# A change to a kernel

A Trainium2 kernel in Tile. Each change is traced through the code before it is run; then its result is given, and at the end why.

## The inputs

From the reference program:

~~~python
D_MODEL = 1024
BATCH = 1
SEQ = 256
DEPTH = 2
HEAD_DIM = 64
A_HEADS = 4
IDX_HEADS = 8
IDX_DIM = 64
DSA_TOPK_MAX = 256
DSA_IDX_SCALE = (IDX_HEADS ** -0.5) * (IDX_DIM ** -0.5)
B_HEADS = 4
MOBA_BLOCK = 256
MOBA_TOPK = 3
MOBA_Q_CHUNK = 64
C_HEADS = 8
Q_BLOCK = 128
D_FF = 2816
ROPE_THETA = 10000.0
RMS_EPS = 1e-6
A_WIDTH = A_HEADS * HEAD_DIM
B_WIDTH = B_HEADS * HEAD_DIM
C_WIDTH = C_HEADS * HEAD_DIM
MIX_WIDTH = A_WIDTH + B_WIDTH + C_WIDTH
IN_SIZES = (A_WIDTH, HEAD_DIM, HEAD_DIM, IDX_HEADS * IDX_DIM, IDX_DIM, IDX_HEADS,
            B_WIDTH, B_WIDTH, B_WIDTH,
            C_WIDTH, C_WIDTH, C_WIDTH, C_HEADS, C_WIDTH)
IN_WIDTH = sum(IN_SIZES)
kernel_name = "hybrid_dsa_moba_fox_macaron"
_drawn_inputs = setup_inputs
def setup_inputs(seed: int = 0) -> dict:
    key = jax.random.key(seed)
    ks = jax.random.split(key, 24)
    def w(k, shape, fan_in):
        return jax.random.normal(k, shape, jnp.float32) * (fan_in ** -0.5)
    def gain(k, shape):
        return 1.0 + 0.05 * jax.random.normal(k, shape, jnp.float32)
    return {
        "x": jax.random.normal(ks[0], (BATCH, SEQ, D_MODEL), jnp.float32),
        "ffn1_norm": gain(ks[1], (DEPTH, D_MODEL)),
        "ffn1_w_gate": w(ks[2], (DEPTH, D_MODEL, D_FF), D_MODEL),
        "ffn1_w_up": w(ks[3], (DEPTH, D_MODEL, D_FF), D_MODEL),
        "ffn1_w_down": w(ks[4], (DEPTH, D_FF, D_MODEL), D_FF),
        "mix_norm": gain(ks[5], (DEPTH, D_MODEL)),
        "w_in": w(ks[6], (DEPTH, D_MODEL, IN_WIDTH), D_MODEL),
        "forget_bias": jax.random.uniform(ks[7], (DEPTH, C_HEADS), jnp.float32, 1.0, 4.0),
        "a_q_norm": gain(ks[8], (DEPTH, HEAD_DIM)),
        "a_k_norm": gain(ks[9], (DEPTH, HEAD_DIM)),
        "b_q_norm": gain(ks[10], (DEPTH, HEAD_DIM)),
        "b_k_norm": gain(ks[11], (DEPTH, HEAD_DIM)),
        "c_q_norm": gain(ks[12], (DEPTH, HEAD_DIM)),
        "c_k_norm": gain(ks[13], (DEPTH, HEAD_DIM)),
        "w_out": w(ks[14], (DEPTH, MIX_WIDTH, D_MODEL), MIX_WIDTH),
        "ffn2_norm": gain(ks[15], (DEPTH, D_MODEL)),
        "ffn2_w_gate": w(ks[16], (DEPTH, D_MODEL, D_FF), D_MODEL),
        "ffn2_w_up": w(ks[17], (DEPTH, D_MODEL, D_FF), D_MODEL),
        "ffn2_w_down": w(ks[18], (DEPTH, D_FF, D_MODEL), D_FF),
    }
def setup_inputs(seed=0):
    import zlib
    import numpy as np
    out = dict(_drawn_inputs(seed))
    spreads = {}
    factors = {'a_q_norm': 6.051,
     'a_k_norm': 5.381,
     'b_q_norm': 6.539,
     'b_k_norm': 7.018,
     'c_q_norm': 6.051,
     'c_k_norm': 5.632}
    for name, (base, spread) in spreads.items():
        noise = np.random.default_rng([zlib.crc32(name.encode()), seed]).standard_normal(out[name].shape)
        drawn = base * np.exp(spread * noise) if base else spread * noise
        out[name] = __import__('jax').numpy.asarray(drawn.astype(out[name].dtype))
    for name, factor in factors.items():
        out[name] = (out[name] * factor).astype(out[name].dtype)
    return out
~~~

## The kernel

This version passes the check below. Parts that the changes do not touch are left out, as marked.

~~~python
import itertools
from contextlib import ExitStack
import numpy as np
import concourse.bass as bass
import concourse.tile as tile
from concourse import mybir
from concourse._compat import with_exitstack
F32 = mybir.dt.float32
F32R = mybir.dt.float32r
I32 = mybir.dt.int32
AF = mybir.ActivationFunctionType
ALU = mybir.AluOpType
AX = mybir.AxisListType
PSUM = bass.MemoryType.PSUM
P = 128
S = 256
D = 1024
KT = D // P
DFF = 2816
NF = DFF // P
DEPTH = 2
HD = 64
TOPK = 64
EPS = 1e-6
NEG = -1e30
IDX_SCALE = (8 ** -0.5) * (64 ** -0.5)
RSQRT_MAGIC = 1597463007.0 - (1 << 22) - (1 << 30)
RAW_BUFS = 5
SPLIT_BUFS = 8
HID_BUFS = 6
DOWN_LAG = 4
OUT_TAIL = 3
HALVES_AHEAD = 2
WARM = 6
BRIDGE = 3
# ... lines 36 to 42 stand in the diff
    m10 d8 m11 d9 v7 e10 o3 f8 f9 e11 h h
    d10 d11 v9 o4 f10 f11
"""
B_TURN, A_ROPE, B_STEP, A_ROOT, A_TURN, SUMS_STEP = 18, 18, 20, 22, 27, 25.2
CHUNKS = [
    ("iq", [(384, 512, 0)]),
    ("ib", [(896, 328, 0), (3272, 8, 328)]),
    ("b", [(1224, 512, 0)]),
    ("a", [(0, 384, 0)]),
    ("ck", [(2248, 512, 0)]),
    ("cq", [(1736, 512, 0)]),
    ("cv", [(2760, 512, 0)]),
    ("cg", [(3280, 512, 0)]),
]
OUT_ORDER = [2, 3, 0, 1, 4, 5, 6, 7]
class Weights:
    def __init__(self, tc, raw_pool, split_pool):
        self.nc = tc.nc
        self.raw_pool, self.split_pool = raw_pool, split_pool
        self.raws, self.units = [], []
        self.raw_tiles, self.split_tiles, self.srcs = {}, {}, {}
# ... lines 64 to 66 left out
    def add_raw(self, shape, parts):
        self.raws.append((shape, parts))
        self.left.append(0)
        return len(self.raws) - 1
    def add_unit(self, raw, view, n, shape):
        self.units.append((raw, view, n, shape))
        self.left[raw] += 1
    def issue(self):
        while self.n_dma < len(self.raws) and self.n_dma < self.n_raw_done + RAW_BUFS:
            shape, parts = self.raws[self.n_dma]
            n = shape[0] * shape[1]
            t = self.raw_pool.tile([P, 2048], F32, name="raw", tag="raw")
            self.raw_tiles[self.n_dma] = t[:, :n].rearrange("p (a b) -> p a b", a=shape[0])
            if self.n_dma >= self.by_hand:
                for i in range(len(parts)):
                    self.load(self.n_dma, i)
            self.n_dma += 1
    def load(self, raw, i):
        at, src = self.raws[raw][1][i]
        self.nc.sync.dma_start(self.raw_tiles[raw][at], src)
    def pump(self, count=1, low=None):
        for _ in range(count):
# ... lines 89 to 94 left out
    def high_tiles(self):
        raw, view, n, shape = self.units[self.n_split]
        src = view(self.raw_tiles[raw])
        h = self.split_pool.tile([P, 1024], F32R, name="wh", tag="wh")
        l = self.split_pool.tile([P, 1024], F32R, name="wl", tag="wl")
        hv = h[:, :n].rearrange("p (a b) -> p a b", a=shape)
        lv = l[:, :n].rearrange("p (a b) -> p a b", a=shape)
        self.split_tiles[self.n_split] = (hv, lv)
        self.srcs[self.n_split] = src
        self.n_split += 1
        return src, hv, lv
    def high(self):
        src, hv, _ = self.high_tiles()
        self.nc.scalar.copy(hv, src)
    def low(self, engine=None):
        hv, lv = self.split_tiles[self.n_low]
        (engine or self.nc.vector).tensor_tensor(lv, self.srcs[self.n_low], hv.bitcast(F32), op=ALU.subtract)
        self.low_done()
    def low_done(self):
        del self.srcs[self.n_low]
# ... lines 115 to 120 left out
    def take(self):
        while self.n_low <= self.n_used:
            self.low()
        r = self.split_tiles.pop(self.n_used)
        self.n_used += 1
        return r
@with_exitstack
def kernel_body(ctx: ExitStack, tc: tile.TileContext, x, ffn1_norm, ffn1_w_gate, ffn1_w_up, ffn1_w_down,
                      mix_norm, w_in, forget_bias, a_q_norm, a_k_norm, b_q_norm, b_k_norm, c_q_norm, c_k_norm,
                      w_out, ffn2_norm, ffn2_w_gate, ffn2_w_up, ffn2_w_down, const, out):
    nc = tc.nc
    cp = ctx.enter_context(tc.tile_pool(name="cp", bufs=1))
    raw_pool = ctx.enter_context(tc.tile_pool(name="raw", bufs=RAW_BUFS))
    split_pool = ctx.enter_context(tc.tile_pool(name="split", bufs=SPLIT_BUFS))
    xp = ctx.enter_context(tc.tile_pool(name="xp", bufs=1))
    hp = ctx.enter_context(tc.tile_pool(name="hp", bufs=HID_BUFS))
    tp = ctx.enter_context(tc.tile_pool(name="tp", bufs=9))
# ... lines 138 to 148 stand in the diff
    cst = cp.tile([P, 644], F32, name="cst")
    ident = cp.tile([P, P], F32, name="ident")
    rows, more_rows = tmp(P)[:16], tmp(P)[:32]
    gT = cp.tile([P, 48], F32, name="gT")
    def load_gains(to, g, eng):
        eng.dma_start(to, g.rearrange("l (k p) -> (l k) p", p=P))
    def turn_gains():
        ps = bank("gu")
        T.transpose(ps[:, :16], rows, ident[:16, :16])
        V.tensor_copy(gT[:, 0:16], ps[:, :16])
    ones = cp.tile([P, P], F32, name="ones")
    G.memset(ones, 1.0)
    minus_half = cp.tile([P, 32], F32, name="minus_half")
    G.memset(minus_half, -0.5)
    G.affine_select(out=ident, in_=ones, pattern=[[-1, P]], compare_op=ALU.is_equal, fill=0.0, base=0,
                    channel_multiplier=1)
    def load_x(mp):
        cols = slice(256 * mp, 256 * mp + 256)
        nc.sync.dma_start(trunk[:, :, cols], x[0].rearrange("(t p) d -> p t d", p=P)[:, :, cols])
    load_x(0)
    load_gains(rows, ffn1_norm, nc.scalar)
    A.activation(tmp(P), ones, AF.Exp)
    def head_gains(l):
        gb = at.tile([P, 6, HD], F32, name="gb", tag="sg")
        for i, g in enumerate((a_q_norm, a_k_norm, b_q_norm, b_k_norm, c_q_norm, c_k_norm)):
            nc.sync.dma_start(gb[:, i], bass.AP(tensor=g.tensor, offset=g.offset + l * HD, ap=[[0, P], [1, HD]]))
        return gb
    W = Weights(tc, raw_pool, split_pool)
    def add_ffn(wg, wu, wd, first=False):
        gsrc, usrc, dsrc = (w.rearrange("(k p) c -> p k c", p=P) for w in (wg, wu, wd))
        rid = {}
        def half(kind, i):
            j = i // 2
            if (kind, j) not in rid:
                if kind == "d":
                    rid[kind, j] = W.add_raw((2, D), [(np.s_[:], dsrc[:, 2 * j:2 * j + 2, :])])
                else:
                    src = gsrc if kind == "g" else usrc
                    src = src[:, :, 256 * j:256 * j + 256]
# ... lines 188 to 211 left out
        for _, cols in CHUNKS:
# ... lines 213 to 235 left out
    for mp in range(2, 4):
        load_x(mp)
    for i in range(2):
        W.load(i, 2)
    load_gains(more_rows[0:16], mix_norm, nc.sync)
    load_gains(more_rows[16:32], ffn2_norm, nc.sync)
# ... lines 242 to 255 left out
    cqa = [at.tile([P, 8, HD], F32, name=f"cqa{t}", tag=f"cqa{t}") for t in range(2)]
    cka = [at.tile([P, 8, HD], F32, name=f"cka{t}", tag=f"cka{t}") for t in range(2)]
    va = [at.tile([P, 8, HD], F32, name=f"va{t}", tag=f"va{t}") for t in range(2)]
    head_of = cp.tile([P, 4, P], F32R, name="head_of")
    lf = at.tile([P, 2, 4, 32], F32, name="lf", tag="lf")
    vA = [at.tile([P, HD], F32, name=f"vA{t}", tag=f"vA{t}") for t in range(2)]
    vB = [at.tile([P, 4, HD], F32, name=f"vB{t}", tag=f"vB{t}") for t in range(2)]
    G.memset(lf, 0.0)
    def mm(o, l, r, start, stop):
        T.matmul(o, l, r, start=start, stop=stop, skip_group_check=True)
    def mm3(o, lhs, rhs, start, stop):
        mm(o, lhs[0], rhs[0], start, False)
        mm(o, lhs[0], rhs[1], False, False)
        mm(o, lhs[1], rhs[0], False, stop)
    def rsqrt(dst, src, per, n, tag):
        y = sm.tile([P, 32], F32, name="y_" + tag, tag="y_" + tag, bufs=1)[:, :n]
        V.tensor_scalar(dst, src, per, EPS, op0=ALU.mult, op1=ALU.add)
        G.tensor_tensor(y, dst, minus_half[:, :n], op=ALU.pow)
        return y
    class Norm:
        def __init__(self, which, l):
            self.col = 16 * which + 8 * l
# ... lines 278 to 301 stand in the diff
            A.activation(tmp(512), trunk[:, t, 512 * c:512 * c + 512], AF.Square,
                         accum_out=self.ss[:, 2 * c + t:2 * c + t + 1])
        def sums(self):
            a = sm.tile([P, 2], F32, name="msq", tag="msq")
# ... lines 306 to 320 stand in the diff
            start, stop)
    def residual(q, ps, factor, cols=slice(0, 512)):
        t, c = q % 2, q // 2
        d = trunk[:, t, 512 * c + cols.start:512 * c + cols.stop]
        V.scalar_tensor_tensor(d, ps, factor, d, op0=ALU.mult, op1=ALU.add)
        return d
    def ffn(norm, nxt, aside=None, first=False):
        hid = {}
        def down(k):
            w = W.take()
            for q in range(4):
                tokens(acc[q], q, hid[k], w, k == 0, False)
            del hid[k]
        def finish(ks):
            ws = [(k, W.take()) for k in ks]
            dst = out[0].rearrange("(t p) d -> p t d", p=P)
            for q in range(4):
                for c in ((0, 512),) if q < 3 else ((0, 256), (256, 512)):
                    c = slice(*c)
                    o = bank("gu")[:, :S] if c.start else acc[q][:, c]
                    if c.start:
                        residual(q, acc[q][:, c], 0.25, c)
                    for k, w in ws:
                        tokens(o, q, hid[k], w, c.start > 0 and k == ks[0], k == ks[-1], c)
                    d = residual(q, o, 0.25, c)
                    at = 512 * (q // 2) + c.start
                    nc.sync.dma_start(dst[:, q % 2, at:at + c.stop - c.start], d)
        class Pair:
            def __init__(self, ws=None):
                self.ws = ws or [[[v[:, k] for k in range(KT)] for v in W.take()] for _ in range(2)]
                self.ps = [bank("gu").rearrange("p (a b) -> p a b", a=2) for _ in range(2)]
            def wide(self, ks):
                for w, ps in zip(self.ws, self.ps):
                    for k in ks:
                        mm(ps, w[0][k], norm.x[:, k], k == 0, False)
            def narrow(self, ks):
                for w, ps in zip(self.ws, self.ps):
                    for k in ks:
                        mm(ps[:, 0], w[1][k], norm.h[:, k], False, k == KT - 1)
            def swapped(self, between):
                for w, ps in zip(self.ws, self.ps):
                    for k in range(KT):
                        mm(ps[:, 0], w[1][k], norm.h[:, k], k == 0, False)
# ... lines 364 to 368 left out
            def both(self, ks=range(KT)):
                self.wide(ks)
                self.narrow(ks)
                return self.ps
        def summed(ps):
            o = tmp(S)
            A.copy(o, ps[:, 1])
            V.tensor_tensor(o, ps[:, 0], o, op=ALU.add)
            return o
        def gated(t_):
            V.tensor_tensor(t_, t_, norm.rb, op=ALU.mult)
            th = tmp(S)
            A.activation(th, t_, AF.Tanh, scale=0.5)
            return t_, th
        def hidden(f, t_, th, u, pumps=1):
            late = f >= NF - 2
            V.tensor_tensor(t_, u, t_, op=ALU.mult)
            hh = hp.tile([P, S], F32R, name="hh", tag="hh")
            hl = hp.tile([P, S], F32R, name="hl", tag="hl")
            (V.tensor_copy if late else A.copy)(hh, t_)
            if not late:
                W.pump(pumps)
            V.tensor_tensor(hl, t_, hh.bitcast(F32), op=ALU.subtract)
            if late:
                W.pump(pumps)
            hid[f] = (hh, hl)
        def silu(t_, th):
            V.scalar_tensor_tensor(t_, th, 1.0, t_, op0=ALU.add, op1=ALU.mult)
            V.tensor_tensor(t_, t_, norm.rb, op=ALU.mult)
        def opening():
            low = [W.high_tiles() for _ in range(2)]
            p0, p1 = (Pair([[[v[:, k, f * P:(f + 1) * P] for k in range(4)] for v in (h, l)] for _, h, l in low])
                      for f in range(2))
            def split(i, m, high, E):
                src, h, l = low[i]
                ks = slice(2 * m, 2 * m + 2)
                high(h[:, ks], src[:, ks])
                E.tensor_tensor(l[:, ks], src[:, ks], h[:, ks].bitcast(F32), op=ALU.subtract)
            def wide(i, k):
                for p in (p0, p1):
                    mm(p.ps[i], p.ws[i][0][k], norm.x[:, k], k == 0, False)
# ... lines 410 to 452 stand in the diff
            src, h, _ = W.high_tiles()
            G.tensor_copy(h, src)
            W.high()
            W.low()
            W.low()
            squares(1)
            high = [W.take() for _ in range(2)]
            for f, p in enumerate((p0, p1)):
                for w, u in zip(p.ws, high):
                    for part, v in zip(w, u):
                        part.extend(v[:, k, f * P:(f + 1) * P] for k in range(4))
            return p0, p1
        lo, hi = range(KT // 2), range(KT // 2, KT)
        if first:
            p0, p1 = opening()
        else:
            p0, p1 = Pair(), Pair()
            p0.wide(lo)
            norm.half(1)
            p0.narrow(lo)
            p1.both(lo)
        W.pump()
        norm.sums()
        (g0, u0), (g1, u1) = p0.both(hi), p1.ps
        W.pump()
        g0, u0 = summed(g0), summed(u0)
        W.pump()
        p1.wide(hi)
        norm.broadcast(first)
        p1.narrow(hi)
        W.pump()
        t_, th = gated(g0)
# ... lines 485 to 488 left out
        acc = [bank("acc") for _ in range(4)]
# ... lines 490 to 531 left out
        ks = list(range(NF - DOWN_LAG, NF))
        return tail(acc, hid, ks, 0.25, nxt) if nxt else finish(ks)
    def tail(acc, rhs, ks, factor, make_norm, late=None):
# ... lines 535 to 559 left out
    def mixer_tables(l):
        gb = head_gains(l)
        for i in range(4):
# ... lines 563 to 567 left out
            G.tensor_tensor(tab[:, i, 0], cs[:, :, 0:64], gs, op=ALU.mult)
            G.tensor_tensor(tab[:, i, 1, :, 0:32], cs[:, :, 64:96], gs[:, :, 32:64], op=ALU.mult)
            G.tensor_tensor(tab[:, i, 1, :, 32:64], cs[:, :, 96:128], gs[:, :, 0:32], op=ALU.mult)
        G.tensor_tensor(gc, gb[:, 4], gb[:, 5], op=ALU.mult)
        G.tensor_scalar(gc, gc, HD ** -0.5, None, op0=ALU.mult)
    def mixer(l, norm, nxt):
        side, count = [], itertools.count()
        step = [0]
        def at_step(n, fn):
            side.append((n, next(count), fn))
# ... lines 578 to 584 left out
        def rope(x, ta, tb, E=G):
            n = x.shape[1]
            bc = lambda a: a[:, None, :].to_broadcast([P, n, a.shape[1]])
            b = tp.tile([P, S], F32, name="swapped", tag="swapped", bufs=2)
            b = heads(b[:, :n * HD], n)
            G.tensor_tensor(b[:, :, 0:32], x[:, :, 32:64], bc(tb[:, 0:32]), op=ALU.mult)
            G.tensor_tensor(b[:, :, 32:64], x[:, :, 0:32], bc(tb[:, 32:64]), op=ALU.mult)
            E.tensor_tensor(x, x, bc(ta), op=ALU.mult)
            E.tensor_tensor(x, x, b, op=ALU.add)
        def scale_heads(dst, x, rs):
            n = dst.shape[1]
            wide = x.to_broadcast([P, n, HD]) if x.shape[1] < n else x
            G.tensor_tensor(dst, wide, rs[:, :, None].to_broadcast([P, n, HD]), op=ALU.mult)
        def squares(ps, t, n):
            sq = tmp(64 * n)
            A.activation(sq, ps, AF.Square, scale=norm.r[:, t:t + 1])
            return heads(sq, n)
        def square_sums(ss, sq):
            V.tensor_reduce(ss, sq, axis=AX.X, op=ALU.add)
        def head_rs(ss, n, tag):
            return rsqrt(ss, ss, 1.0 / HD, n, tag)
        def minus(rs, n, tag):
            m = sm.tile([P, 32], F32, name="minus_" + tag, tag="minus_" + tag, bufs=1)[:, :n]
            G.tensor_scalar(m, rs, -1.0, None, op0=ALU.mult)
            return m
# ... lines 610 to 624 stand in the diff
                mm(b[:, cols], q[rows_], k[rows_], start, True)
        st = {}
        def post_iq(ps):
            rot = [[hp.tile([P, S], F32, name="iqr", tag="hl") for _ in range(2)] for t in range(2)]
            for t in range(2):
                for jj in range(2):
                    evac(rot[t][jj], ps[t][:, jj * S:(jj + 1) * S], t)
                    rope(heads(rot[t][jj], 4), cs[:, t, 0:64], cs[:, t, 64:128], V)
            def turn_iq(jj):
                if jj == 0:
                    st["iqT"] = at.tile([P, 4, S], F32, name="iqT", tag="kT")
                pairs_T(st["iqT"][:, 2 * jj:2 * jj + 2], [rot[t][jj] for t in range(2)])
            for jj in range(2):
                at_step(8 + jj, lambda jj=jj: turn_iq(jj))
        def post_ib(ps):
            ss = sm.tile([P, 2, 4], F32, name="ssbq", tag="ss")
            st["iw"] = at.tile([P, 2, 8], F32, name="iw", tag="iw")
# ... lines 642 to 644 left out
            rot = [hp.tile([P, S], F32, name="bqr", tag="hl") for _ in range(2)]
            ikd = [at.tile([P, 2, HD], F32, name=f"ikd{t}", tag=f"kd{t}") for t in range(2)]
# ... lines 647 to 649 left out
            for t in range(2):
                x = small[t][:, None, 0:64]
                rope(x, cs[:, t, 0:64], cs[:, t, 64:128], V)
                V.tensor_copy(ikd[t], x.to_broadcast([P, 2, HD]))
                V.tensor_tensor(fg[:, t], small[t][:, 72:80], fb[:, l], op=ALU.add)
                V.tensor_scalar(st["iw"][:, t], small[t][:, 64:72], IDX_SCALE, None, op0=ALU.mult)
            sq = []
            for t in range(2):
                evac(rot[t], ps[t][:, 72:328], t)
                sq.append(squares(ps[t][:, 72:328], t, 4))
                rope(heads(rot[t], 4), tab[:, 2, 0, t], tab[:, 2, 1, t])
            def bq_norm():
                for t in range(2):
                    square_sums(ss[:, t], sq[t])
                st["rb"] = minus(head_rs(ss.rearrange("p t h -> p (t h)"), 8, "bq"), 8, "b")
            at_step(9, bq_norm)
            def bq_turn():
                st["bqT"] = at.tile([P, 2, S], F32, name="bqT", tag="qs")
                pairs_T(st["bqT"], rot)
            at_step(B_TURN, bq_turn)
            def log_sigmoid():
                A.activation(la, fg, AF.Abs)
                A.activation(la, la, AF.Exp, scale=-1.0)
                A.activation(la, la, AF.Ln, bias=1.0)
                A.activation(small[0][:, 0:1], ones[:, 0:1], AF.Exp)
            at_step(SUMS_STEP - 3, log_sigmoid)
            def forget():
                for t in range(2):
                    V.scalar_tensor_tensor(lf[:, t, :, 0:8], fg[:, t, None, :].to_broadcast([P, 4, 8]), 0.0,
                                           la[:, t, None, :].to_broadcast([P, 4, 8]), op0=ALU.min, op1=ALU.subtract)
            at_step(SUMS_STEP - 2, forget)
            st["ikT"] = at.tile([P, 1, S], F32, name="ikT", tag="ikT")
            at_step(10, lambda: pairs_T(st["ikT"], [d.rearrange("p a b -> p (a b)") for d in ikd]))
            def index(t):
                n = P * (t + 1)
                per = 4 // (t + 1)
                bs = [[bank("acc") for _ in range(2)] for _ in range(t + 1)]
                for j in range(4):
                    i = j % per
                    products(bs[j // per], slice(i * n, (i + 1) * n), st["iqT"][:, j, t * P:(t + 1) * P],
                             st["ikT"][:, 0, :n], i == 0)
                sc = st["score"][t]
                for g, pair in enumerate(bs):
                    rl = [tmp(512) for _ in pair]
                    for r, b in zip(rl, pair):
                        A.activation(r, b, AF.Relu)
                    for i in range(per):
                        for e in range(2):
                            h = 2 * (g * per + i) + e
                            V.scalar_tensor_tensor(sc, rl[e][:, i * n:(i + 1) * n], st["iw"][:, t, h:h + 1],
                                                   st["cmask"][t] if h == 0 else sc, op0=ALU.mult, op1=ALU.add)
            def index_begin():
                st["score"] = [at.tile([P, P * (t + 1)], F32, name=f"score{t}", tag=f"score{t}") for t in range(2)]
                st["cmask"] = [causal[:, 0:P], causal[:, P:]]
# ... lines 704 to 706 left out
            def topk():
                m8 = [sm.tile([P, 8], F32, name="m8", tag="m8") for t in range(2)]
                for t in range(2):
                    V.max(out=m8[t], in_=st["score"][t])
                for t in range(2):
                    V.match_replace(out=st["score"][t], in_to_replace=m8[t], in_values=st["score"][t],
                                    imm_value=-3e38)
            def amask():
                am = at.tile([P, 3 * P], F32, name="amask", tag="amask")
                V.tensor_scalar(am[:, P:2 * P], st["score"][1][:, 0:P], -2e38, None, op0=ALU.is_gt)
                for t in range(2):
                    V.scalar_tensor_tensor(am[:, 2 * t * P:(2 * t + 1) * P], st["score"][t][:, t * P:(t + 1) * P],
                                           -2e38, future, op0=ALU.is_gt, op1=ALU.max)
                V.tensor_scalar(am, am, NEG, None, op0=ALU.mult)
                st["amask"] = am
# ... lines 722 to 724 left out
            def cumsum():
                b = bank("acc")[:, :S]
                mm(b, lf[:, 0].rearrange("p a b -> p (a b)"), tri, True, False)
                mm(b[:, P:], lf[:, 1].rearrange("p a b -> p (a b)"), tri[:, :P], False, True)
                fs = st["fs"] = at.tile([P, S], F32R, name="fs", tag="fs")
                A.activation(fs, b, AF.Copy, scale=-1.0)
# ... lines 731 to 735 left out
        def post_a(ps):
# ... lines 737 to 759 left out
            def a_turn():
                st["aqT"] = at.tile([P, 2, S], F32, name="aqT", tag="qs")
                st["akT"] = at.tile([P, 1, S], F32, name="akT", tag="ikT")
# ... lines 763 to 765 left out
        def post_b(ps):
# ... lines 767 to 781 left out
            def bk_turn():
                st["bkT"] = at.tile([P, 2, S], F32, name="bkT", tag="kT")
# ... lines 784 to 786 left out
            def qk_b(kind, h):
                return st["bqT"][:, h // 2], st["bkT"][:, h // 2]
            run_heads([("B", h) for h in range(4)], qk_b, "acc", lambda i, fn: at_step(B_STEP + i, fn))
        c_ss = at.tile([P, 2, 2, 8], F32, name="c_ss", tag="c_ss")
        def c_sums(i, dst, ps, when):
            sq = []
            for t in range(2):
                evac(dst[t], heads(ps[t], 8), t)
                sq.append(squares(ps[t], t, 8))
# ... lines 796 to 799 left out
        def post_ck(ps):
            c_sums(0, cka, ps, 21)
        def post_cq(ps):
            c_sums(1, cqa, ps, 25)
            for t in range(2):
                q = cqa[t]
                G.tensor_tensor(q, q, gc[:, None, :].to_broadcast([P, 8, HD]), op=ALU.mult)
            def c_norm():
                rs = head_rs(c_ss.rearrange("p i t h -> p (i t h)"), 32, "c")
                for t in range(2):
                    for i, d in enumerate((cka, cqa)):
# ... lines 811 to 815 left out
                evac(va[t], heads(ps[t], 8), t)
        def post_cg(ps):
            hr = sm.tile([P, 2], F32, name="hr", tag="hr")
            V.tensor_scalar(hr, norm.r, 0.5, None, op0=ALU.mult)
            sg = at.tile([P, 2, 512], F32, name="sg", tag="sg")
            for t in range(2):
                A.activation(sg[:, t], ps[t], AF.Tanh, scale=hr[:, t:t + 1])
            st["sg"] = sg
        def run_heads(hs, qk, tag, emit=None):
            pj, pt, op, sums, bs = {}, {}, {}, {}, {}
            blocks = ((slice(0, P), slice(0, P), slice(0, P)), (slice(P, 3 * P), slice(P, S), slice(0, S)))
            def scores(i):
                kind, h = hs[i]
                if h % 2:
                    return
                q, k = qk(kind, h)
                pair = bs[i], bs[i + 1] = bank(tag), bank(tag)
                if kind == "C":
                    for cols, _, ks in blocks:
                        products(pair, cols, head_of[:, h // 2], st["fs"][:, ks], cols.start == 0)
                for cols, qs, ks in blocks:
                    products(pair, cols, q[:, qs], k[:, ks], kind != "C" and cols.start == 0)
            def masks(i):
                kind, h = hs[i]
                b = bs.pop(i)
                mask = st["amask"] if kind == "A" else causal
                s = tmp(3 * P)
                nm = sm.tile([P, 2], F32, name="nm", tag="nm")
                for t, c in enumerate((slice(0, P), slice(P, 3 * P))):
                    scale = -1.0
                    if kind != "C":
                        col = (5 * t if kind == "A" else 4 * t) + h
                        scale = st["r" + kind.lower()][:, col:col + 1]
                    V.tensor_tensor_reduce(s[:, c], b[:, c], mask[:, c], scale, 3e38, op0=ALU.add, op1=ALU.min,
                                           accum_out=nm[:, t:t + 1])
                pj[i] = (s, nm)
            def exps(i):
                s, nm = pj[i]
                p = pp.tile([P, 3 * P], F32, name="p", tag="p", bufs=P_BUFS)
                sums[i] = sm.tile([P, 2], F32, name="sums", tag="ri", bufs=P_BUFS)
                for t, c in enumerate((slice(0, P), slice(P, 3 * P))):
                    A.activation(p[:, c], s[:, c], AF.Exp, bias=nm[:, t:t + 1], scale=-1.0,
                                 accum_out=sums[i][:, t:t + 1])
                pj[i] = p
            def divide(i):
                p, r = pj[i], sums.pop(i)
                half = (0.5, ALU.mult) if hs[i][0] == "C" else (None,)
                V.reciprocal(r, r)
# ... lines 864 to 876 stand in the diff
                    return
                b = op[i // 2] = bank(tag)[:, :S]
                ds = [pt.pop(i - 1), pt.pop(i)]
                for t in range(2):
                    qs = slice(t * P, S)
                    for j, d in enumerate(ds):
                        v = vA[t] if kind == "A" else (vB if kind == "B" else va)[t][:, h - 1 + j]
                        mm(b[HD * j:HD * (j + 1), qs], v, d[:, 2 * t * P:2 * P + t * P], t == 0, t == 1)
            def outT(i):
                kind, h = hs[2 * i]
                k = dict(A=0, B=2, C=4)[kind] + h // 2
                b = op.pop(i)
                E = V
                if kind == "C":
                    o = tmp(S)
                    V.scalar_tensor_tensor(o, st["gate"][:, h // 2], 1.0, b, op0=ALU.add, op1=ALU.mult)
                    b, E = o, G
                if k < 6:
                    hh = hp.tile([P, S], F32R, name="oh", tag="hh")
                    hl = hp.tile([P, S], F32R, name="ol", tag="hl")
                else:
                    both = tp.tile([P, 512], F32R, name="ohl", tag="tmp")
                    hh, hl = both[:, :S], both[:, S:]
                A.copy(hh, b)
                oT[k] = (hh, hl)
                E.tensor_tensor(hl, b, hh.bitcast(F32), op=ALU.subtract)
            if emit is None:
                return scores, masks, exps, divide, flip, values, outT
            for fn, whens in ((scores, (-0.5, -0.5, -0.5, -0.5)), (masks, (-0.4, 0.5, 1.5, 2.5)),
                              (exps, (0.25, 1.25, 2.8, 2.9)), (divide, (0.9, 1.4, 3.8, 3.9)),
                              (flip, (2.6, 2.7, 5.6, 5.7)), (values, (6.3, 6.3, 6.3, 6.3)), (outT, (6.8, 6.9))):
                for i, when in enumerate(whens):
                    emit(when, lambda fn=fn, i=i: fn(i))
        oT = {}
        posts = dict(iq=post_iq, ib=post_ib, a=post_a, b=post_b, ck=post_ck, cq=post_cq, cv=post_cv, cg=post_cg)
        for name, cols in CHUNKS:
            n = sum(c[1] for c in cols)
            ps = [bank("gu") for _ in range(2)]
            for u in range(4):
                w = W.take()
                for kk in range(2):
                    k = 2 * u + kk
                    for t in range(2):
                        ts = slice(t * P, (t + 1) * P)
                        mm3(ps[t][:, :n], (norm.h[:, k, ts], norm.l[:, k, ts]), [v[:, kk] for v in w],
                            k == 0, k == KT - 1)
                    if name == "iq" and k == 0:
                        norm.half(1)
                if name == "iq" and u == 1:
                    norm.sums()
                step[0] += 1
                run_side()
                W.pump(2 if name == "iq" else 1)
            posts[name](ps)
# ... lines 931 to 936 stand in the diff
            todo += [(j, hf) for j in range(HALVES_AHEAD, 8 - OUT_TAIL) for hf in range(2)]
            w = {}
            for j, hf in todo:
                if hf == 0:
                    w[j] = W.take()
                for q in (2 * hf, 2 * hf + 1):
                    tokens(acc[q], q, oT[OUT_ORDER[j]], w[j], j == 0, False)
                if hf == 1:
                    del w[j]
                    W.pump()
                yield
# ... lines 948 to 973 stand in the diff
                todo[word[0]](int(word[1:] or 0))
        do(AC_ORDER)
        for _ in halves:
            raise AssertionError
        return tail(acc, oT, OUT_ORDER[8 - OUT_TAIL:], 1.0, nxt, do)
    def before_mixer(l):
        if l == 0:
            V.memset(causal[:, P:2 * P], 0.0)
            for t in range(2):
                V.tensor_scalar(causal[:, 2 * t * P:(2 * t + 1) * P], future, NEG, None, op0=ALU.mult)
            A.copy(head_of, cst[:, 640:644, None].to_broadcast([P, 4, P]))
        mixer_tables(l)
    warm = bank("gu")
    def warm_up(n, begin=False):
        for i in range(n):
            mm(warm[:, :P], ones, ones, begin and i == 0, i == n - 1)
    warm_up(WARM, True)
    norm = Norm(0, 0)
    turn_gains()
    for l in range(DEPTH):
        norm = ffn(norm, lambda: Norm(1, l), lambda: before_mixer(l), l == 0)
        norm = mixer(l, norm, lambda: Norm(2, l))
        norm = ffn(norm, (lambda: Norm(0, l + 1)) if l + 1 < DEPTH else None)
# ... lines 997 to 999 left out
def _constants(np):
    inv = (1.0 / np.power(10000.0, np.arange(0, HD, 2, dtype=np.float64) / HD)).astype(np.float32)
    ang = np.arange(S, dtype=np.float32)[:, None] * inv[None, :]
# ... lines 1003 to 1008 left out
def kernel(**inputs):
# ... lines 1010 to 1014 left out
    for name in _INS + ["const"]:
        a = _constants(np) if name == "const" else np.ascontiguousarray(inputs[name])
        arrays[f"in_{name}_dram"] = a
        args.append(nc.dram_tensor(f"in_{name}_dram", a.shape, mybir.dt.from_np(a.dtype),
                                   kind="ExternalInput").ap())
    args.append(nc.dram_tensor("out_0_dram", (1, S, D), F32, kind="ExternalOutput").ap())
# ... lines 1021 to 1024 left out
~~~

## The check

Each version is built for the chip and then run in the instruction-level simulator with its race detector on. The run must end, and the outputs must be finite and agree with the reference within bounds. A version can fail by a data race, a semaphore race, a deadlock, NaN or inf, wrong values, a read of memory that it has not written, or a refusal by the build. The simulator fills memory that was never written with NaN and refuses most reads of bytes that still belong to an earlier tile. Tile gives a tile its slot at its first write; tiles of one tag take their slots in the order in which the code first writes them, while other ready work may be reordered; a deadlock over slots is found when the kernel is built.

## Change 1, to the kernel above

~~~diff
--- before.py
+++ after.py
@@ -36,7 +36,7 @@
 P_BUFS = 6
 AC_ORDER = """
     s0 s2 m0 e0 m1 c0 e1 m2 d0 m3 e2 d1 h h
-    s4 c1 e3 f0 f1 m4 m5 d2 g0 g1 d3 e4 h
+    s4 c1 e3 f0 f1 m4 m5 d2 g d3 e4 h
     v1 s6 e5 f2 f3 o0 m6 d4 m7 d5 h
     v3 e6 o1 f4 f5 e7 s8 h h
     m8 d6 m9 d7 v5 e8 o2 f6 f7 e9 s10 h h
@@ -138,11 +138,30 @@
     sm = ctx.enter_context(tc.tile_pool(name="sm", bufs=4))
     at = ctx.enter_context(tc.tile_pool(name="at", bufs=1))
     pp = ctx.enter_context(tc.tile_pool(name="pp", bufs=4))
-    psum = ctx.enter_context(tc.tile_pool(name="psum", bufs=4, space=PSUM))
+    psum = ctx.enter_context(tc.tile_pool(name="psum", bufs=1, space=PSUM))
     ctx.enter_context(tc.manual_schedule())
     V, A, G, T = nc.vector, nc.scalar, nc.gpsimd, nc.tensor
+    banks = {tag: psum.tile([P, 4, 512], F32, name="ps_" + tag) for tag in ("gu", "acc")}
+    in_turn = dict.fromkeys(banks, 0)
     def bank(tag):
-        return psum.tile([P, 512], F32, name="ps_" + tag, tag=tag)
+        i = in_turn[tag]
+        in_turn[tag] = (i + 1) % 4
+        return banks[tag][:, i]
+    def two(tag):
+        in_turn[tag] += in_turn[tag] % 2
+        i = in_turn[tag] % 4
+        in_turn[tag] = (i + 2) % 4
+        return banks[tag][:, i:i + 2]
+    def turn(ps, i, src):
+        for e in range(2):
+            r = slice(64 * e, 64 * e + 64)
+            T.transpose(ps[:, e, 64 * i:64 * i + 64], src[r], ident[r, r])
+    def turned(ps, i, n=1):
+        ps = ps[:, :, 64 * i:64 * (i + n)]
+        return ps if n == 1 else ps.rearrange("p e (b j) -> p b e j", j=64)
+    def split64(ap):
+        n = ap.shape[1] // P
+        return ap.rearrange("p (e j) -> p e j", e=2) if n == 1 else ap.rearrange("p (b e j) -> p b e j", b=n, e=2)
     def tmp(n):
         return tp.tile([P, 512], F32, name="tmp", tag="tmp")[:, :n]
     trunk = xp.tile([P, 2, D], F32, name="trunk")
@@ -278,24 +297,25 @@
             self.x = xp.tile([P, KT, 2, S], F32R, name="xhl", tag="xhl")
             self.h, self.l = self.x[:, :, 0], self.x[:, :, 1]
             self.ss = sm.tile([P, 4], F32, name="ss4", tag="ss4")
-        def high(self, m, src):
-            A.activation(self.h[:, m], src, AF.Copy, scale=gT[:, self.col + m:self.col + m + 1])
-        def low(self, m, src):
-            V.scalar_tensor_tensor(self.l[:, m], src, gT[:, self.col + m:self.col + m + 1],
-                                   self.h[:, m].bitcast(F32), op0=ALU.mult, op1=ALU.subtract)
-        def turn(self, mp):
-            ps = bank("acc").rearrange("p (m s) -> p m s", m=2)
-            for t in range(2):
-                for i in range(2):
-                    T.transpose(ps[:, i, t * P:(t + 1) * P], trunk[:, t, (2 * mp + i) * P:(2 * mp + i + 1) * P], ident)
+        def turn(self, ms):
+            ps = two("acc")
+            for i, m in enumerate(ms):
+                for t in range(2):
+                    turn(ps, 2 * i + t, trunk[:, t, m * P:(m + 1) * P])
             return ps
+        def parts(self, ms, ps):
+            for i, m in enumerate(ms):
+                A.activation(split64(self.h[:, m]), turned(ps, 2 * i, 2), AF.Copy,
+                             scale=gT[:, self.col + m:self.col + m + 1])
+            for i, m in enumerate(ms):
+                for t in range(2):
+                    ts = slice(t * P, (t + 1) * P)
+                    V.scalar_tensor_tensor(split64(self.l[:, m, ts]), turned(ps, 2 * i + t),
+                                           gT[:, self.col + m:self.col + m + 1], split64(self.h[:, m, ts].bitcast(F32)),
+                                           op0=ALU.mult, op1=ALU.subtract)
         def half(self, c):
-            ps = [self.turn(2 * c + i) for i in range(2)]
-            srcs = [(4 * c + i, ps[i // 2][:, i % 2]) for i in range(4)]
-            for m, src in srcs:
-                self.high(m, src)
-            for m, src in srcs:
-                self.low(m, src)
+            ms = range(4 * c, 4 * c + 4)
+            self.parts(ms, self.turn(ms))
             for t in range(2):
                 self.squares(t, c)
         def squares(self, t, c):
@@ -306,15 +326,15 @@
             V.tensor_tensor(a, self.ss[:, 0:2], self.ss[:, 2:4], op=ALU.add)
             self.r = rsqrt(a, a, 1.0 / D, 2, "n")
         def broadcast(self, more=False):
-            ps = bank("acc")
-            for t in range(2):
-                T.transpose(ps[:, t * P:(t + 1) * P], self.r[:, t:t + 1].to_broadcast([P, P]), ident)
+            ps = two("acc")
+            for t in range(2):
+                turn(ps, t, self.r[:, t:t + 1].to_broadcast([P, P]))
             if more:
-                T.transpose(ps[:, S:S + 32], more_rows, ident[:32, :32])
+                T.transpose(ps[:, 0, S:S + 32], more_rows, ident[:32, :32])
             self.rb = xp.tile([P, S], F32, name="rb", tag="rb")
-            A.copy(self.rb, ps[:, :S])
+            A.copy(split64(self.rb), turned(ps, 0, 2))
             if more:
-                A.copy(gT[:, 16:48], ps[:, S:S + 32])
+                A.copy(gT[:, 16:48], ps[:, 0, S:S + 32])
     def tokens(o, q, hid, w, start, stop, cols=slice(0, 512)):
         t, c = q % 2, q // 2
         mm3(o, [h[:, t * P:(t + 1) * P] for h in hid], [v[:, 0, 512 * c + cols.start:512 * c + cols.stop] for v in w],
@@ -410,43 +430,31 @@
             def narrow(i, k):
                 for p in (p0, p1):
                     mm(p.ps[i][:, 0], p.ws[i][1][k], norm.h[:, k], False, False)
-            def turn(mp):
-                ps = []
-                for m in (2 * mp, 2 * mp + 1):
-                    ps.append(bank("acc")[:, :S])
-                    for t in range(2):
-                        T.transpose(ps[-1][:, t * P:(t + 1) * P], trunk[:, t, m * P:(m + 1) * P], ident)
-                return ps
-            def parts(mp, ps):
-                for i in range(2):
-                    norm.high(2 * mp + i, ps[i])
-                for i in range(2):
-                    norm.low(2 * mp + i, ps[i])
             def squares(c):
                 for t in range(2):
                     norm.squares(t, c)
-            xT = turn(0)
+            xT = norm.turn((0, 1))
             warm_up(BRIDGE)
             for m in range(2):
                 ks = (2 * m, 2 * m + 1)
-                parts(m, xT)
+                norm.parts(ks, xT)
                 split(0, m, G.tensor_copy, V)
                 split(1, m, A.copy, G)
                 for k in ks:
                     wide(0, k)
                 if m:
-                    xT = turn(2)
+                    xT = norm.turn((4, 5))
                 for k in ks:
                     narrow(0, k)
                 if m:
                     squares(0)
-                    parts(2, xT)
-                xT = turn(2 * m + 1)
+                    norm.parts((4, 5), xT)
+                xT = norm.turn((4 * m + 2, 4 * m + 3))
                 for k in ks:
                     wide(1, k)
                 for k in ks:
                     narrow(1, k)
-            parts(3, xT)
+            norm.parts((6, 7), xT)
             for _ in range(2):
                 W.low_done()
                 W.take()
@@ -610,15 +618,12 @@
         def evac(dst, ps, t, scale=None):
             A.activation(dst, ps, AF.Copy, scale=norm.r[:, t:t + 1])
         def pairs_T(dst, xs):
+            ps = two("acc")
             n = dst.shape[1]
-            for j in range(0, n, 2):
-                m = min(2, n - j)
-                ps = bank("acc")
-                for i in range(m):
-                    for t in range(2):
-                        T.transpose(ps[:, i * S + t * P:i * S + (t + 1) * P],
-                                    xs[t][:, (j + i) * P:(j + i + 1) * P], ident)
-                A.copy(dst[:, j:j + m], ps[:, :m * S].rearrange("p (h s) -> p h s", h=m))
+            for i in range(n):
+                for t in range(2):
+                    turn(ps, 2 * i + t, xs[t][:, i * P:(i + 1) * P])
+            A.copy(split64(dst.rearrange("p h s -> p (h s)")), turned(ps, 0, 2 * n))
         def products(bs, cols, q, k, start):
             for e, b in enumerate(bs):
                 rows_ = slice(HD * e, HD * (e + 1))
@@ -864,13 +869,16 @@
                 for t, c in enumerate((slice(0, P), slice(P, 3 * P))):
                     (V if emit else G).tensor_scalar(p[:, c], p[:, c], r[:, t:t + 1], half[0], ALU.mult, *half[1:])
             def flip(i):
-                b = bank(tag)
-                for j in range(3):
-                    T.transpose(b[:, j * P:(j + 1) * P], pj[i][:, j * P:(j + 1) * P], ident)
-                d = pp.tile([P, 3 * P], F32, name="pT", tag="pT")
-                (A.copy if emit or i % 2 else V.tensor_copy)(d, b[:, :3 * P])
-                pt[i] = d
-                del pj[i]
+                if i % 2 == 0:
+                    return
+                ps = two(tag)
+                for e in range(2):
+                    p = pj.pop(i - 1 + e)
+                    for j in range(3):
+                        turn(ps, 3 * e + j, p[:, j * P:(j + 1) * P])
+                for e in range(2):
+                    d = pt[i - 1 + e] = pp.tile([P, 3 * P], F32, name="pT", tag="pT")
+                    (A.copy if emit or e else V.tensor_copy)(split64(d), turned(ps, 3 * e, 3))
             def values(i):
                 kind, h = hs[i]
                 if h % 2 == 0:
@@ -931,6 +939,7 @@
         while side:
             step[0] += 1
             run_side()
+        in_turn["acc"] = 0
         acc = [bank("acc") for _ in range(4)]
         def out_halves():
             todo = [(j, 0) for j in range(HALVES_AHEAD)] + [(j, 1) for j in range(HALVES_AHEAD)]
@@ -948,26 +957,28 @@
         halves = out_halves()
         late_sb = xp.tile([P, 3, 4, S], F32, name="cT", tag="xhl")
         st["gate"] = late_sb[:, 2]
-        def turned(b, dst, src, E):
-            for i in range(2):
-                for t in range(2):
-                    T.transpose(b[:, i * S + t * P:i * S + (t + 1) * P], src(t, i), ident)
-            (E.copy if E is A else E.tensor_copy)(dst, b.rearrange("p (a b) -> p a b", a=2))
+        spare = banks["acc"][:, 2:4]
         def c_T(g):
-            for i, src, E in ((0, cqa, A), (1, cka, V)):
-                flat = [x.rearrange("p h d -> p (h d)") for x in src]
-                turned(acc[2 + i], late_sb[:, i, 2 * g:2 * g + 2],
-                       lambda t, j: flat[t][:, (2 * g + j) * P:(2 * g + j + 1) * P], E)
-        def gate_T(g):
-            turned(acc[2 + g], late_sb[:, 2, 2 * g:2 * g + 2],
-                   lambda t, j: st["sg"][:, t, (2 * g + j) * P:(2 * g + j + 1) * P], A)
+            for i, src in enumerate((cqa, cka)):
+                for j in range(2):
+                    for t in range(2):
+                        flat = src[t].rearrange("p h d -> p (h d)")
+                        turn(spare, 4 * i + 2 * j + t, flat[:, (2 * g + j) * P:(2 * g + j + 1) * P])
+            for i, copy in enumerate((A.copy, V.tensor_copy)):
+                copy(split64(late_sb[:, i, 2 * g:2 * g + 2].rearrange("p h s -> p (h s)")), turned(spare, 4 * i, 4))
+        def gate_T():
+            for j in range(4):
+                for t in range(2):
+                    turn(spare, 2 * j + t, st["sg"][:, t, j * P:(j + 1) * P])
+            for j in (0, 2):
+                A.copy(split64(late_sb[:, 2, j:j + 2].rearrange("p h s -> p (h s)")), turned(spare, 2 * j, 4))
         def qk_ac(kind, h):
             if kind == "A":
                 return st["aqT"][:, h // 2], st["akT"][:, 0]
             return late_sb[:, 0, h // 2], late_sb[:, 1, h // 2]
         hs = [("A", h) for h in range(4)] + [("C", h) for h in range(8)]
         scores, masks, exps, divide, flip, values, outT = run_heads(hs, qk_ac, "gu")
-        todo = dict(s=scores, m=masks, e=exps, d=divide, f=flip, v=values, o=outT, c=c_T, g=gate_T,
+        todo = dict(s=scores, m=masks, e=exps, d=divide, f=flip, v=values, o=outT, c=c_T, g=lambda _: gate_T(),
                     h=lambda _: next(halves))
         def do(text):
             for word in text.split():
~~~

### Trace

1. Hunks, in order.
 - AC_ORDER: `g0 g1` becomes `g`.
 - Pools: psum gets bufs=1 and two tiles [P,4,512] F32, `ps_gu` and `ps_acc`. `bank` and `two` hand out views by counter. `turn`, `turned` and `split64` are new.
 - Norm: `turn`, `parts`, `half` and `broadcast` use two acc banks.
 - `opening`: turns go through `norm.turn` and `norm.parts`.
 - `pairs_T`: one pair of acc banks.
 - `flip`: acts on odd i only and writes two banks of `tag` for two heads.
 - Before `acc`: `in_turn["acc"] = 0`.
 - `c_T` and `gate_T`: transpose into `spare`, acc banks 2 and 3.

2. Space and tile identity. Each tile is 4*512*4 = 8192 bytes per partition, so two make 16384, exactly PSUM. The names differ. How an absent tag is derived inside a comprehension is not decided by a printed line. `cst`, `ident` and `gT` also carry only a name in a bufs=1 pool and are live together, which fits a tag per name.

3. Transpose shape. `T.transpose(ps[:, e, 64 * i:64 * i + 64], src[r], ident[r, r])`: the input is [64,128] at partition 0 or 64, the identity is the [64,64] diagonal block, the output is [128,64]. Do two row tiles meet in one bank? The Trainium skill's PSUM page says different row tiles may not access one bank at the same time. Here e selects the bank, so rows 0-63 go to one bank and rows 64-127 to the other; within a `turn` group they stay apart.

4. Layout. `turned` reads p, b, e, j with steps 64, 512, 1; `split64` writes column 128b+64e+j. Source token 64e+j of block b sits in bank e, column 64b+j, so the mapping is right. For `half`, i reaches 7 and fills 512 columns. For `flip`, 3*e+j reaches 5, 384 columns. For `pairs_T` with n=2 it reaches 3, 256 columns. One instruction reading across two PSUM banks is allowed on TRN2. The vector operation in `parts` takes only one PSUM tensor.

5. Opening on acc. `two` gives (0,1), (2,3), (0,1), (2,3) for pairs (0,1), (2,3), (4,5), (6,7). Each `parts` is written before its banks come round again: `parts((0,1))` precedes turn (4,5), and `parts((2,3))` precedes turn (6,7). Broadcast takes (0,1); `more_rows` lands at columns 256:288 of the first bank, beyond the 128 used. The counter is then 2, so ffn's `acc` is banks 2,3,0,1. If the tail asks for `two` after q=0,1 it gets 2,3, which are acc[0] and acc[1]. The tail's lines are left out.

6. Warm bank. `warm` is gu bank 0, `turn_gains` is bank 1, p0 takes 2,3 and p1 takes 0,1. `warm_up(BRIDGE)` writes bank 0 before p1's first `k == 0` start matmul, and nobody reads the warm data. Harmless.

7. Spare banks. After the reset `acc[2]` and `acc[3]` are banks 2 and 3, equal to `spare`. The first two `h` are (0,0) and (1,0), which write only acc[0] and acc[1]. The third `h`, (0,1), follows `g`, and c0 and c1 are earlier. `c_T` fills 4*1+2+1 = index 7, 512 columns. Its readers s4 to s10 follow. No overlap of live data.

8. What replaced slot ownership? Formerly every `bank()` was a tile holding its slot until its last access. Now a bank is a slice of a tile that lives for the whole kernel. The counter never looks at whether an earlier value was read; dependencies only follow the accesses in code order. So a later write issued before the earlier value's reader is simply ordered first, and the value is lost. The gu walk in AC_ORDER must be done by hand.

9. Starting value. gu calls so far are warm and gains (2), opening's pairs (4), and pairs of two per feature tile and per chunk. Some ffn lines are hidden, but an even start is expected; take 0 (2 only renames banks).
 - s0: 0,1. s2: 2,3. m0 to m3 read all four.
 - s4: 0,1; counter 2.
 - f1: `two` gives 2,3; read at once; counter 0.
 - m4, m5 read 0,1.
 - v1: `b = op[i // 2] = bank(tag)[:, :S]` gives 0; counter 1.
 - s6: banks 1,2; counter 3.
 - f2 returns. f3: `in_turn[tag] += in_turn[tag] % 2` makes 4, i = 0, so banks 0,1.

10. Who still needs banks 0 and 1? The line reads `v1 s6 e5 f2 f3 o0 m6 d4 m7`. Bank 0 columns 0:256 hold head pair A0/A1's output, read only by `outT(0)` at o0, after f3. Bank 1 columns 0:384 hold C head 2's scores, read at m6, also after f3. f3 writes columns 0:384 of both. Both values are overwritten.

11. Does another start parity save it? At f3 the live data is v1 (one bank), s6 (two), plus two for the flip: five banks out of four. No rotation can fit that. The old flip took one bank for f2, read it, and reused it for f3: four at most. The collision is therefore certain.

12. Form of the failure. o0 copies transposed probabilities of A2/A3 as attention output of A0/A1. m6 adds the mask to probabilities rather than scores. All bytes were written inside the same long-lived tile, so a stale-tile refusal has nothing to catch. V and A readers against T writers of the same tile are ordered by dependencies. Values are finite: probabilities lie in 0..1, and each softmax sum keeps its maximum term. No cycle arises over PSUM slots, since no PSUM slot is awaited.

13. Row tiles at that point. s6's rows 0-63 product wrote bank 1 and f3's rows 64-127 transpose writes bank 1 soon after, with the rows 0-63 transpose between them. Matmuls start in order and that middle one needs the same rows, so overlap is unlikely, though a bank conflict cannot be wholly excluded.

14. Later places. v3 follows at counter 2: bank 2, where s6's second bank was already read by m7. f5 then takes counter 3 to 0,1, with bank 2 untouched. s8 takes 2,3 after o1 read bank 2. v5 gets 0, f7 comes after o2. The fault at f3 is enough: it corrupts both layers' A and C heads.

15. Weighing: the build and early stages look sound. The certain fault is f3 overwriting unread v1 and s6 banks, ordered but wrong. Forecast: finite outputs that miss the reference, with a row-tile bank conflict a distant second.

Verdict before the run: it gives wrong values (chance of passing: 3 in 100).

### Result

The version failed with a data race.

~~~text
PsumBankConflict: PSUM bank conflict (core 0): PE WRITE(ps_gu_87) and the earlier PE WRITE(ps_gu_87) both use PSUM bank 3, partitions 0-31, and nothing orders them: the earlier instruction is PE instruction #1642 and engine PE is only synchronized with PE instructions through #1625. PSUM collision: two Tensor Engine matmuls from different row tiles (stationary operands at SBUF partitions 0 and 64, tiling mode 64x128) write the same PSUM bank quadrant (partitions 0-127 and 0-127) without ordering. The PE array runs different row tiles of one tiling mode concurrently; on trn2 this is NRT error 1004 (PSUM_COLLISION) at 4 or more fp32 columns per matmul and silently wrong sums at 1-2 columns.
Prior Instruction I-3205 :  PE Matmult out=[dt.float32@ps_gu_87_set+1664:[[2048, 128], [1, 256]]] in=[dt.float32@cT_3030_set+1280:[[3072, 64], [1, 256]], dt.float32@cT_3030_set+384:[[3072, 64], [1, 128]]] start_tensor_calc=False stop_tensor_calc=True tile_size=(64, 128) tile_position=(0, 0) 
Current Instruction I-3212 :  PE Matmult out=[dt.float32@ps_gu_87_set+1536:[[2048, 128], [1, 64]]] in=[dt.float32@ident_91_set+8256:[[128, 64], [1, 64]], dt.float32@p_3084_set+24576:[[384, 64], [1, 128]]] start_tensor_calc=True stop_tensor_calc=True is_transpose=True tile_size=(64, 128) tile_position=(64, 0) 
~~~

## Trying a fix

Steps 9 and 10 found it; step 13 misjudged the form. Starting from 2, their bank 1 is bank 3: I-3205 is s6's product (rows 0-63), I-3212 f3's transpose (rows 64-127). Scores need aligned pairs, and o0 must precede f3.

~~~diff
--- before.py
+++ after.py
@@ -38,5 +38,5 @@
     s0 s2 m0 e0 m1 c0 e1 m2 d0 m3 e2 d1 h h
     s4 c1 e3 f0 f1 m4 m5 d2 g d3 e4 h
-    v1 s6 e5 f2 f3 o0 m6 d4 m7 d5 h
+    v1 s6 e5 o0 f2 f3 m6 d4 m7 d5 h
     v3 e6 o1 f4 f5 e7 s8 h h
     m8 d6 m9 d7 v5 e8 o2 f6 f7 e9 s10 h h
@@ -835,5 +835,6 @@
                     return
                 q, k = qk(kind, h)
-                pair = bs[i], bs[i + 1] = bank(tag), bank(tag)
+                ps = two(tag)
+                pair = bs[i], bs[i + 1] = ps[:, 0], ps[:, 1]
                 if kind == "C":
                     for cols, _, ks in blocks:
~~~

Counting from 0, s6 now takes 2,3 and f3 takes 0,1 after o0 has read v1's bank 0. Later rounds already place each o before its flip: s8 gets 2,3, f7 2,3, s10 0,1, f9 and f11 0,1, each read out beforehand. An odd start is rounded up when all gu banks are dead. The left-out side steps on acc and the tail remain the risk; a hidden overwrite there would give wrong values. Chance of passing: 83 in 100.

The patched version passed the check.

The run confirms that aligned score pairs plus an earlier o0 remove the conflict and the overwrite; it is not a chip run. The patch cures the fault, though neither hunk was tested alone. It gives up v1's result waiting across f3: f3 now waits for o0's read. What the forecast says of the side steps on acc and of the tail rests on left-out lines; only the passing run speaks for them.

## Why change 1 failed

The PSUM page of the Trainium skill gives the rule: different row tiles may not write one bank at the same time, and software must order them. Before the change each `bank` call made its own tile, so a later user of a slot waited for the release of the earlier one, and the transposes of `flip` used all 128 rows. Whether this pair overlaps on a chip was not run. A chip would give wrong values regardless, because f3 also destroys values not yet read.

The trace in hindsight. Step 13 reached the exact pair under other bank names, then judged that "overlap is unlikely", though it did not wholly exclude a conflict. It relied on in-order starts and one middle transpose. The TensorE page of the Trainium skill shows row tiles running together about 4 ns apart, so start order is no protection. Nor is the middle transpose: one matmul's drain overlaps the next one's fill, so its start does not show that s6's write has ended. The question needed was which wait stands between s6 and f3. The printed order `s6 e5 f2 f3 o0 m6` has no reader of s6's bank there. Step 15 carried the error into its forecast: it called the conflict "a distant second" and expected finite wrong outputs, whereas that conflict is what stopped the run.

Step 3 tested row tiles only within one `turn` group, not against `products` on an unaligned pair from two `bank(tag)` calls.

Steps 10 and 11 hold for the printed order: the overwrite of v1 and s6 is real, but it was not the fault reported. The patched version lacks it, since o0 reads v1's bank before f3 and s6 starts on an even bank, apart from f3's pair.

To carry over. When matmuls and transposes of fewer than 128 rows share PSUM banks, tabulate row tile per bank and quadrant across successive users. Wherever the row tile changes within one tiling mode, look for what makes PE wait until the first write is complete before it starts the second. In Tile, a read of that bank by another engine between the two writes does this; queue order alone does not.
